# A change to a kernel

A Trainium2 kernel in raw Bass. Each change is traced through the code before it is run; then its result is given, and at the end why.

## The inputs

From the reference program:

~~~python
D_MODEL = 1024
BATCH = 1
SEQ = 512
DEPTH = 2
D_MIX = D_MODEL
A_WIDTH = D_MIX // 2
B_WIDTH = D_MIX - A_WIDTH
A_HEADS = 4
A_HEAD_DIM = A_WIDTH // A_HEADS
CHUNK = 128
B_HEADS = 4
B_VAL_DIM = B_WIDTH // B_HEADS
B_KEY_DIM = B_VAL_DIM // 2
QK_WIDTH = B_HEADS * B_KEY_DIM
GATE_RANK = 16
GATE_NORMALIZER = 16.0
N_IN = 2 * A_WIDTH + 2 * QK_WIDTH + 2 * B_WIDTH + 2 * GATE_RANK
D_FF = 2816
CONV_WIDTH = 3
EPS = 1e-6
kernel_name = "hybrid_gmlp_gla_convffn_encoder"
_drawn_inputs = setup_inputs
def setup_inputs(seed: int = 0) -> dict:
    key = jax.random.key(seed)
    ks = jax.random.split(key, 20)
    f32 = jnp.float32
    nrm = lambda k, shape, scale: jax.random.normal(k, shape, f32) * scale
    return {
        "x": nrm(ks[0], (BATCH, SEQ, D_MODEL), 1.0),
        "g_mix": 1.0 + nrm(ks[1], (DEPTH, D_MODEL), 0.02),
        "w_in": nrm(ks[2], (DEPTH, D_MODEL, N_IN), D_MODEL ** -0.5),
        "w_s": nrm(ks[3], (DEPTH, A_HEADS, CHUNK, CHUNK), CHUNK ** -0.5),
        "b_s": 1.0 + nrm(ks[4], (DEPTH, A_HEADS, CHUNK), 0.1),
        "ln_g": 1.0 + nrm(ks[5], (DEPTH, A_HEADS, A_HEAD_DIM), 0.02),
        "ln_b": nrm(ks[6], (DEPTH, A_HEADS, A_HEAD_DIM), 0.02),
        "w_gate_f": nrm(ks[7], (DEPTH, GATE_RANK, QK_WIDTH), GATE_RANK ** -0.5),
        "b_gate_f": nrm(ks[8], (DEPTH, QK_WIDTH), 0.1),
        "w_gate_b": nrm(ks[9], (DEPTH, GATE_RANK, QK_WIDTH), GATE_RANK ** -0.5),
        "b_gate_b": nrm(ks[10], (DEPTH, QK_WIDTH), 0.1),
        "g_gla": 1.0 + nrm(ks[11], (DEPTH, B_HEADS, B_VAL_DIM), 0.02),
        "w_out": nrm(ks[12], (DEPTH, D_MIX, D_MODEL), D_MIX ** -0.5),
        "g_ffn": 1.0 + nrm(ks[13], (DEPTH, D_MODEL), 0.02),
        "w_up": nrm(ks[14], (DEPTH, D_MODEL, 2 * D_FF), D_MODEL ** -0.5),
        "conv_w": nrm(ks[15], (DEPTH, CONV_WIDTH, 2 * D_FF), CONV_WIDTH ** -0.5),
        "conv_b": nrm(ks[16], (DEPTH, 2 * D_FF), 0.02),
        "w_down": nrm(ks[17], (DEPTH, D_FF, D_MODEL), D_FF ** -0.5),
        "g_final": 1.0 + nrm(ks[18], (D_MODEL,), 0.02),
    }
def setup_inputs(seed=0):
    import zlib
    import numpy as np
    out = dict(_drawn_inputs(seed))
    spreads = {}
    factors = {'ln_g': 4.7,
     'ln_b': 4.745,
     'b_gate_f': 3.6,
     'b_gate_b': 3.343,
     'g_gla': 5.315,
     'g_ffn': 2.988,
     'conv_b': 3.093,
     'g_final': 2.906}
    for name, (base, spread) in spreads.items():
        noise = np.random.default_rng([zlib.crc32(name.encode()), seed]).standard_normal(out[name].shape)
        drawn = base * np.exp(spread * noise) if base else spread * noise
        out[name] = __import__('jax').numpy.asarray(drawn.astype(out[name].dtype))
    for name, factor in factors.items():
        out[name] = (out[name] * factor).astype(out[name].dtype)
    return out
~~~

## The kernel

This version passes the check below. Parts that the changes do not touch are left out, as marked.

~~~python
from contextlib import ExitStack
import concourse.bass as bass
from concourse import mybir
F32 = mybir.dt.float32
F32R = mybir.dt.float32r
U32 = mybir.dt.uint32
ALU = mybir.AluOpType
AXIS = mybir.AxisListType
ACT = mybir.ActivationFunctionType
P = 128
D, S, DEPTH = 1024, 512, 2
KT = D // P
CH = S // P
HEADS, DK = 4, 64
# ... lines 15 to 17 left out
H = S // 2
# ... lines 19 to 39 left out
PART_QUADS = (range(0, FIRST_QUADS), range(FIRST_QUADS, FIRST_QUADS + KP), range(FIRST_QUADS + KP, QUADS))
# ... lines 41 to 58 left out
def unit_of(q, i):
    return QUAD_UNIT[q] + (FIRST_ORDER.index(i) if q == 0 else i)
# ... lines 61 to 76 left out
def wide(i, half):
    return N_WIDE + 2 * WIDE_ORDER.index(i) + half
SECOND = RING - 1
MIXER_LOADS = 5
LOADS = [MIXER_LOADS + 2 + FULL_PARTS * (2 if j == RING - 1 else 1) for j in range(RING)]
# ... lines 82 to 87 stand in the diff
        + ["ffn_spread"])
NSIDE = len(SIDE)
PAIRED = {f"score_{d}{h}": (2 * h + "fb".index(d) + 2) % RING for h in range(4) for d in "fb"}
PAIRED |= {f"z{t}": (t + 3) % RING for t in range(4)}
# ... lines 92 to 94 left out
X_GROUPS = ((0,), (1,), (2,), (3,), (4, 5), (6, 7))
W_PARTS = (slice(0, 2 * P), slice(2 * P, 4 * P), slice(4 * P, SLAB))
def encoder(nc, xT, slabs, rank_w, gate_w, gate_b, spatial_w, spatial_b, ln_gb, gains, gla_gain, conv, consts, outT):
    with ExitStack() as ctx:
        def sb(name, shape, dt=F32):
            return ctx.enter_context(nc.sbuf_tensor(name, shape, dt))
        def sem(name):
            return ctx.enter_context(nc.semaphore(name))
# ... lines 103 to 105 left out
        with (nc.sbuf_tensor("m_hi", [P, KP * 3 * H], F32R) as m_hi,
              nc.sbuf_tensor("m_lo", [P, KP * 3 * H], F32R) as m_lo):
# ... lines 108 to 132 left out
        rstdT = sb("rstdT", [P, S])
        ssq = sb("ssq", [P, S])
# ... lines 135 to 142 left out
        gains_sb = sb("gains_sb", [P, (2 * DEPTH + 1) * KT])
# ... lines 144 to 147 left out
        ones = ones_r[:, :].bitcast(F32)
        eps = sb("eps", [P, 1])
        std = sb("std", [P, CH])
        rstd = sb("rstd", [P, CH])
# ... lines 152 to 160 left out
        ident, after = (consts_sb[:, i * P:(i + 1) * P] for i in range(2))
        def slot(i, n=1):
            return arena[:, i * S:(i + n) * S]
        kT, qT = [slot(0), slot(1)], [slot(2), slot(3)]
        A = [slot(h) for h in range(4)]
        keT = [slot(4 + t) for t in range(4)]
        kend = [slot(c) for c in range(4)]
# ... lines 168 to 174 stand in the diff
        vb = [slot(16 + t) for t in range(4)]
        mt = vb
        state = arena[:, 20 * S:23 * S].rearrange("p (s d r e) -> p s d r e", s=3, d=2, r=2)
        z = [slot(i) for i in range(4)]
        t_raw, pair_raw = slot(2, 2)[:, 0:3 * H], slot(20, 2)
        t1_raw = mixer_sb[:, SLAB:2 * SLAB]
        m_pair_raw = [slot(16, 2), slot(18, 2), slot(20, 2), slot(16, 2)]
        m_raw, m1_raw = va[:, 0:3 * H], va[:, 2 * S:4 * S]
# ... lines 183 to 186 left out
        p5_copy, p1_copy, u2_copy = slot(20), slot(21), slot(22)
# ... lines 188 to 194 left out
        raw0, raw1, raw2 = [raw(0), slot(4, 2)], [raw(1), slot(6, 2)], [raw(2), mixer_sb[:, 0:SLAB]]
# ... lines 196 to 198 left out
        ffn_sq = [slot(0), slot(1)]
        acc = [ctx.enter_context(nc.psum_tensor(f"acc{i}", [P, S], F32)) for i in range(RING)]
# ... lines 201 to 206 left out
        ssq_part = side_banks[2][:, :]
        side_at = {name: i for i, name in enumerate(SIDE)}
        def side(name):
            return side_banks[PAIRED[name] if name in PAIRED else side_at[name] % RING]
        def half_bank(half, m):
            return acc[(m + 2 * half) % RING]
        last_sum = [acc[3], acc[2]]
        last_spread = [side_banks[1][:, HALVES[0]], side_banks[0][:, HALVES[1]]]
        def featT(hi, k):
            if k < 4:
                return (feat_hi if hi else feat_lo)[:, k * S:(k + 1) * S]
            return (feat2_hi if hi else feat2_lo)[:, (k - 4) * S:(k - 3) * S]
        def rank_part(lo):
            return rank_split[:, :].rearrange("p (k copy two r) -> p k copy two r", k=KT, copy=2, two=2)[:, :, :, lo, :]
        def rank_of(L):
            raw = rank_raw[:, bass.ds(L * RW, RW)].rearrange("p (k r) -> p k r", k=KT)
            return raw.unsqueeze(2).broadcast_to([P, KT, 2, 2 * RANK])
        def xg_out(m):
            return slot(12 + m)
# ... lines 226 to 235 left out
        side_ready = sem("side_ready")
        scored = [sem("scored_even"), sem("scored_odd")]
        o_summed = sem("o_summed")
        ones_set = sem("ones_set")
        rank_hi_done, rank_lo_done = sem("rank_hi_done"), sem("rank_lo_done")
        xg_hi_done, xg_ready = sem("xg_hi_done"), sem("xg_ready")
# ... lines 242 to 248 stand in the diff
        softplus_done, negative_done, cum_done = sem("softplus_done"), sem("negative_done"), sem("cum_done")
        total_done = sem("total_done")
        cum_exp_done = sem("cum_exp_done")
        end_exp_done = sem("end_exp_done")
# ... lines 253 to 269 left out
        final_done, out_stored = sem("final_done"), sem("out_stored")
        half_ready, x_half_done = sem("half_ready"), sem("x_half_done")
        sq_half_done, ssq_half_done = sem("sq_half_done"), sem("ssq_half_done")
# ... lines 273 to 278 left out
        s3_added = [sem(f"s3_added{i}") for i in range(2)]
        s4_added = [sem(f"s4_added{i}") for i in range(2)]
        s2_loaded = [sem(f"s2_loaded{i}") for i in range(2)]
        s2_added = [sem(f"s2_added{i}") for i in range(2)]
# ... lines 283 to 288 stand in the diff
                                                      sem("t_raw_done"))
        t_hi_done, t_ready = sem("t_hi_done"), sem("t_ready")
        t1_hi_done, t1_ready = sem("t1_hi_done"), sem("t1_ready")
        copied = sem("copied")
# ... lines 293 to 311 left out
        def load_x(eng, g):
            first, n = X_GROUPS[g][0], len(X_GROUPS[g])
# ... lines 314 to 318 left out
        def _(sp):
            def low_of(L, unit):
                sp.wait_ge(lo_done, L * NU + (unit + 1 + RING))
            def load_slab(L, n, j):
                sp.dma_start(raw(j), block_of(L * NS + n)).then_inc(raw_loaded[j], 16)
            def load_first(L, j):
                sp.wait_ge(lo_done, L * NU + (j + 1))
                load_slab(L, j, j)
            def load_wide(L):
                for t in range(2):
                    sp.wait_ge(z_ready[t], L * 2 + 2)
                sp.dma_start(two(wide_raw[2]), wide_block(L, 0)).then_inc(third_loaded, 16)
                low_of(L, N_VB + 1)
                sp.dma_start(two(wide_raw[0]), wide_block(L, 0)).then_inc(first_loaded, 16)
                low_of(L, N_VB + 3)
                sp.dma_start(two(wide_raw[1]), wide_block(L, 1)).then_inc(wide_loaded, 16)
                low_of(L, wide(S2_, 1))
                sp.wait_ge(s4_made, 16 * L + 16)
                sp.dma_start(two(wide_raw[2]), wide_block(L, 2)).then_inc(third_loaded, 16)
                low_of(L, wide(S4_, 1))
                sp.wait_ge(third_added, 48 * L + 48)
                sp.dma_start(two(wide_raw[1]), wide_block(L, 3)).then_inc(wide_loaded, 16)
# ... lines 341 to 348 left out
            def load_a21(L, q):
                sp.dma_start(raw1[PARITY[q]], block(L, q, 1)).then_inc(a21_loaded[PARITY[q]], 16)
            def load_a11(L, q):
                sp.dma_start(raw0[PARITY[q]], block(L, q, 0)).then_inc(a11_loaded[PARITY[q]], 16)
            def load_a12(L, q):
                sp.dma_start(raw2[PARITY[q]], block(L, q, 2)).then_inc(a12_loaded[PARITY[q]], 16)
            def load_a22(L, q):
                sp.dma_start(raw(3), block(L, q, 3)).then_inc(a22_loaded, 16)
            def load_s2(L, q):
                sp.dma_start(s2_raw[PARITY[q]], block(L, q, 0)).then_inc(s2_loaded[PARITY[q]], 16)
            def load_down(L, d, m):
                source = block_of(L * NS + (DOWN_SLAB[d] + m))
                if d and m < SECOND:
                    sp.dma_start(second[m], source).then_inc(second_loaded[m], 16)
                else:
                    sp.dma_start(raw(m % RING), source).then_inc(raw_loaded[m % RING], 16)
            def load_first_part(L):
# ... lines 366 to 373 left out
                sp.dma_start(raw(2), block(L, 0, 2)).then_inc(a12_again, 16)
# ... lines 375 to 378 left out
                sp.wait_ge(t1_ready, (L * 2 + 2) * KP)
                sp.wait_ge(t_raw_done, (L * 2 + 2) * KP)
# ... lines 381 to 409 left out
            def load_next_first(L, d):
                first = PART_QUADS[d][-1] + 1
# ... lines 412 to 416 left out
            def load_quads(L, d):
                first, last = PART_QUADS[d][0], PART_QUADS[d][-1]
# ... lines 419 to 470 left out
            sp.dma_start(rank_raw[:, 0:DEPTH * RW], rank_w).then_inc(rank_loaded, 16)
            load_first(0, 2)
            load_first(0, 3)
            with sp.Fori(0, DEPTH) as L:
                with sp.If(L > 0):
                    for j in range(RING):
                        load_first(L, j)
                with sp.If(L < 1):
                    sp.dma_start(consts_sb[:, :], consts).then_inc(vec_loaded, 16)
                    sp.dma_start(gla_sb[:, :], gla_gain).then_inc(vec_loaded, 16)
                    sp.dma_start(conv_sb[:, :], conv).then_inc(vec_loaded, 16)
                    sp.dma_start(gate_b_sb[:, :], gate_b).then_inc(vec_loaded, 16)
                for dst, src in (
                        (gate_sb[:, :], gate_w[bass.ds(L, 1), :, :].rearrange("o p n -> (o p) n")),
                        (spatial_sb[:, :], spatial_w[bass.ds(L, 1), :, :].rearrange("o p n -> (o p) n")),
                        (spatial_b_sb[:, :], spatial_b[bass.ds(L, 1), :].broadcast_to([P, HEADS * P])),
                        (ln_sb[:, :], ln_gb[bass.ds(L, 1), :].broadcast_to([P, 2 * HEADS * P]))):
                    sp.dma_start(dst, src).then_inc(par_loaded, 16)
# ... lines 489 to 492 left out
                load_first_part(L)
                for d in range(1, LAST + 1):
                    load_quads(L, d)
# ... lines 496 to 506 stand in the diff
        @block.gpsimd
        def _(pool):
            pool.memset(ones, 1.0).then_inc(ones_set, 1)
# ... lines 510 to 537 left out
            def combine(L, k):
# ... lines 539 to 544 left out
                pool.tensor_tensor(t2, b22, t1, ALU.add).then_inc(t2_done, 1)
                pool.wait_ge(t2_done, (2 * L + 1) * KP + (k + 1))
                pool.tensor_tensor(t_raw[:, H:2 * H], b11, t2, ALU.subtract)
                pool.tensor_tensor(t_raw[:, 2 * H:3 * H], b21, t2, ALU.subtract).then_inc(t_raw_done, 1)
            def combine_first(L, k):
# ... lines 550 to 556 left out
                pool.tensor_tensor(t2, b22, t1, ALU.add).then_inc(t2_done, 1)
                pool.wait_ge(t2_done, 2 * L * KP + (k + 1))
                pool.tensor_tensor(m_raw[:, H:2 * H], b11, t2, ALU.subtract)
                pool.tensor_tensor(m_raw[:, 2 * H:3 * H], b21, t2, ALU.subtract).then_inc(t_raw_done, 1)
            def begin_s2(L):
                pool.wait_ge(third_loaded, 32 * L + 16)
                pool.dma_start(two(wide_raw[2]), wide_block(L, 2), accum_op=ALU.add).then_inc(third_added, 16)
            def end_s2(L):
                pool.wait_ge(third_added, 48 * L + 16)
                pool.dma_start(two(wide_raw[2]), wide_block(L, 3), accum_op=ALU.add).then_inc(third_added, 16)
            def wide_s3(L):
                low_done(L * NU + wide(A11_, 1))
                pool.dma_start(two(wide_raw[0]), wide_block(L, 2), accum_op=ALU.add).then_inc(s3_made, 16)
            def wide_s4(L):
                low_done(L * NU + wide(A12_, 1))
                pool.wait_ge(third_added, 48 * L + 32)
                pool.dma_start(wide_raw[1], wide_raw[2], accum_op=ALU.add).then_inc(s4_made, 16)
            def wide_s1(L):
                pool.wait_ge(third_loaded, 32 * L + 32)
                pool.dma_start(two(wide_raw[2]), wide_block(L, 3), accum_op=ALU.add).then_inc(third_added, 16)
# ... lines 577 to 610 left out
            def add_s1(L, q):
                has_come(a21_loaded, L, q)
                pool.dma_start(raw1[PARITY[q]], block_of(L * NS + QUAD_SLAB[q] + 3),
                               accum_op=ALU.add).then_inc(s1_added[PARITY[q]], 16)
            def add_s2(L, q):
                has_come(s2_loaded, L, q)
                has_come(s1_added, L, q)
                pool.dma_start(s2_raw[PARITY[q]], raw1[PARITY[q]], accum_op=ALU.add).then_inc(s2_added[PARITY[q]], 16)
            def add_s3(L, q):
                low_done(L * NU + unit_of(q, A11_))
                pool.dma_start(raw0[PARITY[q]], block_of(L * NS + QUAD_SLAB[q] + 1),
                               accum_op=ALU.add).then_inc(s3_added[PARITY[q]], 16)
            def add_s4(L, q):
                low_done(L * NU + unit_of(q, A12_))
                has_come(s2_added, L, q)
                pool.dma_start(raw2[PARITY[q]], s2_raw[PARITY[q]], accum_op=ALU.add).then_inc(s4_added[PARITY[q]], 16)
            def first_s4(L):
                has_come(s2_added, L, 0)
                pool.wait_ge(a12_again, 16 * (L + 1))
                pool.dma_start(raw(2), s2_raw[PARITY[0]], accum_op=ALU.add).then_inc(s4_added[PARITY[0]], 16)
# ... lines 631 to 648 left out
            for L in range(DEPTH):
# ... lines 650 to 675 left out
                for d in range(LAST + 1):
# ... lines 677 to 680 left out
                    for m in range(KT):
                        if d == LAST and m == RING:
                            break
                        low(L, DOWN_UNIT[d] + m, second[m] if d and m < SECOND else raw(m % RING))
                        if d < LAST and m == 3:
                            add_s1(L, last + 1)
# ... lines 687 to 692 stand in the diff
                w = slice(j * SLAB, (j + 1) * SLAB)
                act.activation(w_hi[:, w], w_raw[:, w], ACT.Copy).then_inc(hi_done, 1)
            def gain_hi(m, r, n=S):
                act.activation(xg_hi[:, bass.ds(m * S, n)], x[:, bass.ds(m * S, n)], ACT.Copy,
                               scale=gains_sb[:, bass.ds(r * KT + m, 1)]).then_inc(xg_hi_done, 1)
            def square(m, r, buffer, of=sq):
                act.activation(of[buffer], x[:, bass.ds(m * S, S)], ACT.Square).then_inc(sq_done, 1)
            def emit(m, j, r, x_count, final_norm_after, of=sq):
# ... lines 701 to 707 left out
                if final_norm_after:
                    with act.If(r < 2 * DEPTH):
                        gain_hi(m, r)
            def root(name, done, count, r_ap, scale, n):
                act.wait_ge(side_ready, count)
                act.activation(r_ap, side(name)[:, 0:n], ACT.Sqrt, bias=eps[:, 0:1], scale=scale).then_inc(done, 1)
            act.dma_start(gains_sb[:, :], gains).then_inc(gains_loaded, 16)
# ... lines 715 to 718 left out
            def rank_hi(L):
                act.activation(rank_part(0), rank_of(L), ACT.Copy).then_inc(rank_hi_done, 1)
# ... lines 721 to 725 left out
            def split_part(j, part):
# ... lines 727 to 731 left out
                act.activation(w_hi[:, w], w_raw[:, w],
                               ACT.Copy).then_inc(hi_part[j] if part < 2 else hi_done, 1)
# ... lines 734 to 759 left out
            with act.Fori(0, DEPTH) as L:
                def acc_at(n):
                    act.wait_ge(acc_ready, L * NU + n)
                def side_wait(name):
                    act.wait_ge(side_ready, L * NSIDE + (side_at[name] + 1))
                def high(unit, source):
                    act.wait_ge(acc_ready, L * NU + (unit_before(unit) + 1))
                    act.activation(weights(unit)[0], source, ACT.Copy).then_inc(hi_done, counted(unit))
# ... lines 768 to 770 left out
                def high_value(s):
                    acc_at(s + 1)
                    act.wait_ge(raw_loaded[s], 16 * (L * LOADS[s]) + 16 * 2)
                    act.activation(weights(N_VB + s)[0], raw(s), ACT.Copy).then_inc(hi_done, counted(N_VB + s))
# ... lines 775 to 777 left out
                def high_after_values(i, half, here, made, each, group):
                    act.wait_ge(group_used, L * 3 + group)
                    act.wait_ge(made, 16 * each * L + 16)
                    act.activation(weights(wide(i, half))[0], wide_raw[here][:, half * SLAB:(half + 1) * SLAB],
                                   ACT.Copy).then_inc(hi_done, 1)
# ... lines 783 to 789 left out
                def first_high(k):
                    act.wait_ge(t_raw_done, L * 2 * KP + (k + 1))
                    act.activation(m_hi[:, k * 3 * H:(k + 1) * 3 * H], m_raw, ACT.Copy,
                                   scale=-1.0).then_inc(t_hi_done, 1)
# ... lines 794 to 805 left out
                for t in range(4):
# ... lines 807 to 810 left out
                    act.activation(softplus[t], softplus[t], ACT.Exp, scale=-1.0).then_inc(softplus_done, 1)
                high_value(3)
                first_high(1)
                for t in range(CH):
                    act.wait_ge(softplus_done, L * 12 + (2 * t + 2))
                    act.activation(softplus[t], softplus[t], ACT.Ln, bias=ones[:, 0:1]).then_inc(softplus_done, 1)
# ... lines 817 to 868 left out
                def high_gated(h):
                    side_wait(f"turned{h}")
                    act.activation(featT(True, h), side(f"turned{h}")[:, :], ACT.Copy,
                                   scale=gla_sb[:, bass.ds(L * HEADS + h, 1)]).then_inc(feat_hi_done, 1)
# ... lines 873 to 914 left out
                act.activation(o_std[:, :], o_sum[:, :], ACT.Sqrt, bias=eps[:, 0:1],
                               scale=1.0 / P).then_inc(o_std_done, 1)
# ... lines 917 to 939 left out
                def t_high(k):
# ... lines 941 to 943 left out
                    act.activation(t_hi[:, k * 3 * H:(k + 1) * 3 * H], t_raw, ACT.Copy,
                                   scale=-1.0).then_inc(t_hi_done, 1)
                def out_gain(m):
# ... lines 947 to 951 left out
                    act.activation(y[m % 2][:, 0:n], x[:, m * S:m * S + n], ACT.Copy,
                                   scale=gains_sb[:, bass.ds((L * 2 + 1) * KT + m, 1)]).then_inc(gain_copied, 1)
# ... lines 954 to 1007 left out
                def quad_step(d, q):
                    first, last = PART_QUADS[d][0], PART_QUADS[d][-1]
# ... lines 1010 to 1136 left out
                act.activation(ln_std[:, 0:1], ones[:, 0:1], ACT.Sqrt)
                for m in range(KT):
                    if m in TAIL:
                        with act.If(L < DEPTH - 1):
# ... lines 1141 to 1143 left out
            def square_half(half, m):
                n = half * len(TAIL) + TAIL.index(m)
                act.wait_ge(x_half_done, n + 1)
                if half == 0:
                    act.wait_ge(ssq_added, 2 * DEPTH * KT + m - 1)
                act.activation(sq[m % 2][:, HALVES[half]], x[:, m * S:(m + 1) * S][:, HALVES[half]],
                               ACT.Square).then_inc(sq_half_done, 1)
            def root_half(half):
                c = slice(half * CH // 2, (half + 1) * CH // 2)
# ... lines 1153 to 1164 stand in the diff
                w = bass.ds(m * S, S)
                dve.wait_ge(xg_hi_done, r * KT + m + 1)
                dve.scalar_tensor_tensor(out=xg_lo[:, w], in0=x[:, w], scalar=gains_sb[:, bass.ds(r * KT + m, 1)],
                                         in1=xg_hi[:, w].bitcast(F32), op0=ALU.mult,
                                         op1=ALU.subtract).then_inc(xg_ready, 1)
            def add_square(m, r, buffer, of=sq):
                dve.wait_ge(sq_done, r * KT + m + 1)
                if m == 0:
                    dve.tensor_copy(ssq_part, of[buffer]).then_inc(ssq_added, 1)
                else:
                    dve.wait_ge(ssq_added, r * KT + m)
                    dve.tensor_tensor(ssq_part if m < KT - 1 else ssq[:, :], ssq_part, of[buffer],
                                      ALU.add).then_inc(ssq_added, 1)
            def token_scale(r):
                dve.wait_ge(stdT_done, r + 1)
                dve.reciprocal(rstdT[:, :], rstdT[:, :]).then_inc(rstdT_done, 1)
            def token_scale_on_partitions(L):
                dve.wait_ge(std_done, L + 1)
                dve.reciprocal(rstd[:, :], std[:, :]).then_inc(rstd_done, 1)
# ... lines 1184 to 1203 left out
            with dve.Fori(0, DEPTH) as L:
                def acc_at(n):
                    dve.wait_ge(acc_ready, L * NU + n)
                def side_wait(name):
                    dve.wait_ge(side_ready, L * NSIDE + (side_at[name] + 1))
# ... lines 1209 to 1212 left out
                dve.tensor_tensor(rankT[:, :], side("rankT")[:, :], rstdT[:, :],
                                  ALU.mult).then_inc(rankT_done, 1)
                with dve.If(L < DEPTH - 1):
                    rank_lo(L + 1)
                for t in range(2):
                    acc_at(N_K + t + 1)
                    dve.tensor_tensor(kT[t], acc[t][:, :], rstdT[:, :], ALU.mult).then_inc(kT_done, 1)
                def first_low(k):
                    w = slice(k * 3 * H, (k + 1) * 3 * H)
                    dve.wait_ge(t_hi_done, L * 2 * KP + (k + 1))
                    dve.scalar_tensor_tensor(out=m_lo[:, w], in0=m_raw, scalar=-1.0, in1=m_hi[:, w].bitcast(F32),
                                             op0=ALU.mult, op1=ALU.subtract).then_inc(t_ready, 1)
                for t in range(2):
                    acc_at(N_Q + t + 1)
                    dve.scalar_tensor_tensor(out=qT[t], in0=acc[2 + t][:, :], scalar=DK ** -0.5, in1=rstdT[:, :],
                                             op0=ALU.mult, op1=ALU.mult).then_inc(qT_done, 1)
# ... lines 1229 to 1236 left out
                for t in range(4):
                    dve.wait_ge(softplus_done, L * 12 + (8 + t + 1))
                    dve.wait_ge(negative_done, L * 4 + (t + 1))
                    for c in range(CH):
                        first, last = c * P, (c + 1) * P - 1
                        w = slice(first, last + 1) if t < 2 else slice(last, first - 1 if c else None, -1)
                        dve.tensor_tensor_scan(side(f"z{t}")[:, w], side(f"z{t}")[:, w], softplus[t][:, w], 0.0,
                                               ALU.add, ALU.subtract).then_inc(cum_done, 1)
                first_low(2)
                dve.wait_ge(qT_done, L * 2 + 2)
                for t in range(4):
                    dve.wait_ge(cum_exp_done, L * 12 + (3 * t + 2))
                    dve.tensor_tensor(qd[t], qd[t], qT[t % 2], ALU.mult).then_inc(qk_done, 1)
                    dve.tensor_tensor(ki[t], ki[t], kT[t % 2], ALU.mult).then_inc(qk_done, 1)
                first_low(3)
                for t in range(4):
                    dve.wait_ge(end_exp_done, L * 16 + 4 * (t + 1))
                    dve.tensor_tensor(keT[t], side(f"z{t}")[:, :], kT[t % 2], ALU.mult).then_inc(keT_done, 1)
# ... lines 1255 to 1257 left out
                def add_va(t, products, before, n):
# ... lines 1259 to 1261 left out
                    dve.tensor_tensor(vt, vt, acc[2 + t % 2][:, :], ALU.add).then_inc(va_added, 1)
                def add_g(t, products, bank):
                    acc_at(N_WIDE + 2 * products)
                    dve.wait_ge(kept, L * 8 + 8)
                    dve.scalar_tensor_tensor(out=g[t], in0=acc[bank][:, :], scalar=-1.0, in1=g[t],
                                             op0=ALU.mult, op1=ALU.subtract).then_inc(g_added, 1)
# ... lines 1268 to 1275 left out
                for s in range(1, 3):
                    side_wait(f"state{s}")
                    dve.wait_ge(state_done, L * 9 + (1 + 4 * (s - 1)))
                    for dr in range(4):
                        chunk = s if dr < 2 else CH - 1 - s
                        dve.scalar_tensor_tensor(out=state[:, s, dr // 2, dr % 2, :],
# ... lines 1282 to 1284 left out
                                                 op0=ALU.mult, op1=ALU.add).then_inc(state_done, 1)
# ... lines 1286 to 1454 left out
                def first_rest():
# ... lines 1456 to 1463 left out
                    for t, bank, copy, added in ((1, 1, p5_copy, c22_added), (0, 0, p1_copy, c21_added)):
                        dve.scalar_tensor_tensor(out=y_of[:, 1, :, t, :], in0=halves(acc[bank][:, :]), scalar=-1.0,
                                                 in1=halves(copy), op0=ALU.mult, op1=ALU.subtract).then_inc(added, 1)
                    scale(0, 1)
                def scale(q, j):
                    for added in ((c21_added, c22_added) if j % 2 else (c11_added, c12_added)):
                        dve.wait_ge(added, quad_at(q) + 1)
                    dve.tensor_tensor(y[j], y[j], rstdT[:, :], ALU.mult).then_inc(scaled[j], 1)
                def taps(q, j):
                    coef = ((L * FT + (2 * q + j // 2)) * 2 + j % 2) * 4
                    dve.wait_ge(centred[j], quad_at(q) + 1)
                    for tap, to, of in ((0, z[j][:, 1:S], y[j][:, 0:S - 1]),
                                        (2, z[j][:, 0:S - 1], y[j][:, 1:S])):
                        dve.scalar_tensor_tensor(out=to, in0=of,
                                                 scalar=conv_sb[:, bass.ds(coef + tap, 1)], in1=to,
                                                 op0=ALU.mult, op1=ALU.add).then_inc(tapped[j], 1)
                        dve.wait_ge(tapped[j], quad_at(q) * 2 + (tap // 2 + 1))
                def gate(q, b):
                    dve.wait_ge(silu_made[b], quad_at(q) + 1)
                    dve.tensor_tensor(gated[b], silu_of[b], z[2 * b + 1], ALU.mult).then_inc(gate_made[b], 1)
# ... lines 1484 to 1577 left out
                def last_down(m):
                    down_add(DOWN_UNIT[LAST], m)
                    if m in TAIL:
                        gain_lo(m, L * 2 + 2)
                    add_square(m, L * 2 + 2, m % 2)
                    if m not in TAIL:
                        with dve.If(L < DEPTH - 1):
                            gain_lo(m, L * 2 + 2)
                for m in range(KT):
                    if m in TAIL:
                        with dve.If(L < DEPTH - 1):
                            last_down(m)
                    else:
                        last_down(m)
            def add_half(half, m):
                w = HALVES[half]
# ... lines 1594 to 1616 stand in the diff
                dve.wait_ge(side_ready, DEPTH * NSIDE + 2 * half + 2)
# ... lines 1618 to 1636 stand in the diff
            def three(out, w_pair, a_pair, first, last):
                (wh, wl), (ah, al) = w_pair, a_pair
                pe.matmul(out, wh, ah, start=first, stop=False)
                pe.matmul(out, wh, al, start=False, stop=False)
# ... lines 1641 to 1648 left out
            def project(j, source, blocks=KT, ready=None, unit=None):
                for k in range(blocks):
                    if ready is not None:
                        pe.wait_ge(ready[0], ready[1] + (k + 1))
                    last = three(acc[j][:, :], w_block(j, k * P) if unit is None else weights(unit, k * P, P),
# ... lines 1654 to 1666 left out
            def token_sums(name, r):
# ... lines 1668 to 1671 left out
                last.then_inc(side_ready, 1)
            def keep_busy(products):
                for _ in range(products):
                    pe.matmul(side_banks[3][:, 0:P], ones, ones, start=True, stop=True)
            def spread(name, d):
                pe.matmul(side(name)[:, :], ones[:, :], d, start=True, stop=True).then_inc(side_ready, 1)
# ... lines 1678 to 1680 left out
            for L in range(DEPTH):
# ... lines 1682 to 1720 left out
                last.then_inc(side_ready, 1)
# ... lines 1722 to 1734 left out
                def values():
                    for n, s in enumerate(VALUE_ORDER):
                        slab_wait(N_VB + s)
                        for kk in range(2):
                            k = 2 * s + kk
                            first, last_k = n == 0 and kk == 0, n == RING - 1 and kk == 1
# ... lines 1741 to 1790 left out
                def score_pair(pair):
# ... lines 1792 to 1795 left out
                    for c in range(CH):
                        early, late = slice(c * P, c * P + DK), slice(c * P + DK, (c + 1) * P)
                        every = slice(c * P, (c + 1) * P)
# ... lines 1799 to 1892 left out
                def product(bank, unit, moving, first, pairs=range(KP), ready=None):
                    slab_wait(unit)
                    for k in pairs:
                        if ready is not None:
                            pe.wait_ge(*ready(k))
                        for r in range(2):
# ... lines 1899 to 1901 left out
                            pe.matmul(out, wh, xh, start=(first and k == 0 and r == 0), stop=False,
                                      skip_group_check=True)
                            pe.matmul(out, wh, xl, start=False, stop=False, skip_group_check=True)
                            last = pe.matmul(out, wl, xh, start=False, stop=(k == KP - 1),
                                             skip_group_check=True)
# ... lines 1907 to 1944 left out
                def up_products(d, q):
                    quads = L * QUADS + q
                    own, other = bank_of(q)
# ... lines 1948 to 1967 left out
                def down_products(d, tiles):
# ... lines 1969 to 1972 left out
                    own, other = bank_of(PART_QUADS[d][-1])
# ... lines 1974 to 1981 left out
                    for k, j in order:
# ... lines 1983 to 1987 left out
                        last = three(acc[j][:, :], weights(n + j, k * P, P), feat(k), k == 0, k == blocks - 1)
# ... lines 1989 to 1995 left out
                for d in range(LAST + 1):
# ... lines 1997 to 1999 left out
                    down_products(d, KT if d < LAST or L < DEPTH - 1 else TAIL[0])
            def half_tile(half, m, blocks):
                j, w = m % RING, HALVES[half]
                n = (DEPTH - 1) * NU + DOWN_UNIT[LAST] + m
                if half == 0:
                    pe.wait_ge(lo_done, n + 1 + RING)
                pe.wait_ge(x_done, (DEPTH - 1) * NX + 3 * KT + m + 2 * half - RING + 1 + RING)
                for k in blocks:
                    last = three(half_bank(half, m)[:, w], w_block(j, k * P), (feat(k)[0][:, w], feat(k)[1][:, w]),
                                 k == 0, k == KT - 1)
# ... lines 2010 to 2024 stand in the diff
            half_tile(1, TAIL[0], every)
            half_tile(1, TAIL[1], every[:2])
            token_sums_half(0)
            half_tile(1, TAIL[1], every[2:])
            spread_half(0)
            keep_busy(6)
            token_sums_half(1)
            keep_busy(6)
            spread_half(1)
def kernel(x, g_mix, w_in, w_s, b_s, ln_g, ln_b, w_gate_f, b_gate_f, w_gate_b, b_gate_b,
           g_gla, w_out, g_ffn, w_up, conv_w, conv_b, w_down, g_final):
    import numpy as np
    import concourse.bacc as bacc
    from concourse.bass_utils import run_bass_kernel_spmd
    ins = [np.asarray(a) for a in (x, g_mix, w_in, w_s, b_s, ln_g, ln_b, w_gate_f, b_gate_f, w_gate_b, b_gate_b,
# ... lines 2040 to 2043 left out
    def channel_major(w, rows, col):
        t = len(rows) // P
        out = np.zeros((P, SLAB), f32)
        out[:, :t * P] = w[rows.start:rows.stop, col:col + P].reshape(t, P, P).transpose(1, 0, 2).reshape(P, t * P)
# ... lines 2048 to 2051 left out
    def token_major(w, s, col):
        return w[2 * s * P:2 * (s + 1) * P, col:col + S].reshape(2, P, S).transpose(1, 0, 2).reshape(P, SLAB)
    def wide_major(w, odd, half, col):
        rows = w.reshape(KP, 2, P, -1)[2 * half:2 * half + 2, odd, :, col:col + S]
# ... lines 2056 to 2060 left out
    every = range(0, D)
# ... lines 2062 to 2069 left out
        for first in range(FIRST_TILES - KT, FT, KT):
# ... lines 2071 to 2105 left out
~~~

## The check

Each version is built for the chip and then run in the instruction-level simulator with its race detector on. The run must end, and the outputs must be finite and agree with the reference within bounds. A version can fail by a data race, a semaphore race, a deadlock, NaN or inf, wrong values, a read of memory that it has not written, or a refusal by the build. The simulator fills memory that was never written with NaN and refuses most reads of bytes that still belong to an earlier tile. The race detector takes semaphore waits and drains, with what follows from them, as order. Queue order serves between TensorE's matmuls and transposes, except in the row-tile case below; on another engine it does not order a compute instruction's write after an earlier compute instruction's read, whatever the distance. It also counts as data races, when nothing orders them, two engines on one PSUM bank and 32-partition quadrant, reads included; two matmuls from different row tiles of one tiling mode into one bank and quadrant; and two Pool instructions in which different Q7 cores both read or both write the same 16 partitions, the cores being counted from each operand's start partition. A wait on an engine's compute instruction covers its earlier compute instructions. Most reads of SBUF or PSUM bytes last written under another tensor's name are refused, padding included.

## Change 1, to the kernel above

~~~diff
--- before.py
+++ after.py
@@ -82,6 +82,7 @@
 COPIES = 4
 HALVES = (slice(0, S // 2), slice(S // 2, S))
 TAIL = (KT - 2, KT - 1)
+POOL_FINAL = ((KT - 2, KT - 1), (KT - 4, KT - 3))
 SIDE = (["rankT", "spread", "sum"]
         + [f"keys{c}" for c in range(4)] + [f"state{s}" for s in range(3)]
         + [f"mix{h}" for h in range(4)] + [f"turned{h}" for h in range(4)]
@@ -168,7 +169,6 @@
         osq = keT
         softplus = [slot(12 + t) for t in range(4)]
         qd = [slot(8 + t) for t in range(4)]
-        diag = slot(11)
         ki = [slot(12 + t) for t in range(4)]
         g = ki
         sq = [slot(12 + i) for i in range(8)]
@@ -242,7 +242,6 @@
         sq_done, ssq_added = sem("sq_done"), sem("ssq_added")
         std_done, rstd_done = sem("std_done"), sem("rstd_done")
         stdT_done, rstdT_done = sem("stdT_done"), sem("rstdT_done")
-        diag_done = sem("diag_done")
         kT_done, qT_done = sem("kT_done"), sem("qT_done")
         rankT_done = sem("rankT_done")
         z_ready = [sem("z_ready_even"), sem("z_ready_odd")]
@@ -283,6 +282,7 @@
         a12_again, gain_copied = sem("a12_again"), sem("gain_copied")
         first_loaded, wide_loaded, third_loaded = sem("first_loaded"), sem("wide_loaded"), sem("third_loaded")
         third_added, s3_made, s4_made = sem("third_added"), sem("s3_made"), sem("s4_made")
+        half_scaled, half_spread, pool_final = sem("half_scaled"), sem("half_spread"), sem("pool_final")
         kept, va_added, g_added = sem("kept"), sem("va_added"), sem("g_added")
         second_loaded = [sem(f"second_loaded{m}") for m in range(SECOND)]
         pair_scaled, t1_raw_done, t2_done, t_raw_done = (sem("pair_scaled"), sem("t1_raw_done"), sem("t2_done"),
@@ -496,11 +496,14 @@
                     load_downs(L, d)
             def store(half, first, n):
                 w = HALVES[half]
-                sp.wait_ge(final_done, half * KT + first + n)
+                if first in POOL_FINAL[half]:
+                    sp.wait_ge(pool_final, 2 * half + 2)
+                else:
+                    sp.wait_ge(final_done, half * (KT - 2) + first + n - (2 if first > POOL_FINAL[half][0] else 0))
                 sp.dma_start(outT[first * P:(first + n) * P, w].rearrange("(k p) s -> p k s", p=P),
                              slot(12 + first, n).rearrange("p (k s) -> p k s", k=n)[:, :, w]
                              ).then_inc(out_stored, 16)
-            stores = [(0, m, 2) for m in range(0, KT, 2)] + [(1, 0, 2), (1, 2, 2), (1, 4, 2), (1, 6, 1), (1, 7, 1)]
+            stores = [(0, m, 2) for m in (0, 2, 6, 4)] + [(1, 0, 2), (1, 4, 2), (1, 2, 2), (1, 6, 1), (1, 7, 1)]
             for half, first, n in stores:
                 store(half, first, n)
             sp.wait_ge(out_stored, 16 * len(stores))
@@ -687,6 +690,13 @@
                         if d < LAST and m == 5:
                             add_s2(L, last + 1)
                 low_slabs(at + NU - RING, at + NU)
+            for half in range(2):
+                for n, m in enumerate(POOL_FINAL[half]):
+                    out = xg_out(m)[:, HALVES[half]]
+                    pool.wait_ge(half_scaled, 2 * half + n + 1)
+                    if n == 0:
+                        pool.wait_ge(half_spread, half + 1)
+                    pool.tensor_tensor(out, out, rstdT[:, HALVES[half]], ALU.mult).then_inc(pool_final, 1)
         @block.scalar
         def _(act):
             def split_hi(j):
@@ -1153,12 +1163,26 @@
                 act.wait_ge(side_ready, DEPTH * NSIDE + 2 * half + 1)
                 act.activation(std[:, c], last_sum[half][:, c], ACT.Sqrt, bias=eps[:, 0:1],
                                scale=1.0 / D).then_inc(std_done, 1)
+            def scale_half(half, m):
+                col = 2 * DEPTH * KT + m
+                act.activation(xg_out(m)[:, HALVES[half]], x[:, m * S:(m + 1) * S][:, HALVES[half]], ACT.Copy,
+                               scale=gains_sb[:, col:col + 1]).then_inc(half_scaled, 1)
+            def copy_spread(half):
+                act.wait_ge(side_ready, DEPTH * NSIDE + 2 * half + 2)
+                act.activation(rstdT[:, HALVES[half]], last_spread[half], ACT.Copy).then_inc(half_spread, 1)
             square_half(0, TAIL[0])
             square_half(0, TAIL[1])
+            act.wait_ge(ssq_half_done, 1)
+            for m in POOL_FINAL[0]:
+                scale_half(0, m)
             square_half(1, TAIL[0])
             root_half(0)
+            for m in POOL_FINAL[1]:
+                scale_half(1, m)
             square_half(1, TAIL[1])
+            copy_spread(0)
             root_half(1)
+            copy_spread(1)
         @block.vector
         def _(dve):
             def gain_lo(m, r):
@@ -1594,23 +1618,16 @@
                 dve.wait_ge(half_ready, half * len(TAIL) + TAIL.index(m) + 1)
                 x_half = x[:, m * S:(m + 1) * S][:, w]
                 dve.tensor_tensor(x_half, x_half, half_bank(half, m)[:, w], ALU.add).then_inc(x_half_done, 1)
-            def add_square_half(half, m):
+            def add_square_half(half):
                 w = HALVES[half]
-                n = half * len(TAIL) + TAIL.index(m)
-                dve.wait_ge(sq_half_done, n + 1)
-                if n == 0:
+                dve.wait_ge(sq_half_done, 2 * half + 1)
+                if half == 0:
                     dve.wait_ge(ssq_added, (2 * DEPTH + 1) * KT - 2)
-                total_sq = ssq if m == TAIL[1] else ssq_part
-                dve.tensor_tensor(total_sq[:, w], ssq_part[:, w], sq[m % 2][:, w], ALU.add).then_inc(ssq_half_done, 1)
-            def diagonal(half):
+                dve.tensor_tensor(ssq[:, w], ssq_part[:, w], sq[TAIL[0] % 2][:, w], ALU.add).then_inc(ssq_half_done, 1)
+            def last_scale(half):
                 c = slice(half * CH // 2, (half + 1) * CH // 2)
                 dve.wait_ge(std_done, DEPTH + half + 1)
                 dve.reciprocal(rstd[:, c], std[:, c]).then_inc(rstd_done, 1)
-                dve.wait_ge(rstd_done, DEPTH + half + 1)
-                dve.tensor_tensor(diag[:, HALVES[half]].rearrange("p (c i) -> p c i", c=CH // 2),
-                                  ident.unsqueeze(1).broadcast_to([P, CH // 2, P]),
-                                  rstd[:, c].unsqueeze(2).broadcast_to([P, CH // 2, P]),
-                                  ALU.mult).then_inc(diag_done, 1)
             def finish(half, m):
                 w = HALVES[half]
                 col = 2 * DEPTH * KT + m
@@ -1618,19 +1635,20 @@
                 dve.scalar_tensor_tensor(out=xg_out(m)[:, w], in0=x[:, m * S:(m + 1) * S][:, w],
                                          scalar=gains_sb[:, col:col + 1], in1=last_spread[half],
                                          op0=ALU.mult, op1=ALU.mult).then_inc(final_done, 1)
-            for half, m in ((0, TAIL[0]), (0, TAIL[1]), (1, TAIL[0])):
-                add_half(half, m)
-                add_square_half(half, m)
-            diagonal(0)
+            own = [[m for m in range(KT) if m not in POOL_FINAL[half]] for half in range(2)]
+            add_half(0, TAIL[0])
+            add_square_half(0)
+            add_half(0, TAIL[1])
+            add_half(1, TAIL[0])
+            add_square_half(1)
+            last_scale(0)
             add_half(1, TAIL[1])
-            finish(0, 0)
-            add_square_half(1, TAIL[1])
-            for m in range(1, 4):
+            for m in own[0][:4]:
                 finish(0, m)
-            diagonal(1)
-            for m in range(4, KT):
+            last_scale(1)
+            for m in own[0][4:]:
                 finish(0, m)
-            for m in range(KT):
+            for m in own[1]:
                 finish(1, m)
         @block.tensor
         def _(pe):
@@ -2010,15 +2028,23 @@
                 if blocks[-1] == KT - 1:
                     last.then_inc(half_ready, 1)
             def token_sums_half(half):
-                pe.wait_ge(ssq_half_done, 2 * half + 2)
-                for c in range(half * CH // 2, (half + 1) * CH // 2):
-                    last = pe.matmul(last_sum[half][:, c:c + 1], ssq[:, c * P:(c + 1) * P], ones[:, 0:1],
+                chunks = range(half * CH // 2, (half + 1) * CH // 2)
+                pe.wait_ge(ssq_half_done, half + 1)
+                for c in chunks:
+                    pe.matmul(last_sum[half][:, c:c + 1], ssq[:, c * P:(c + 1) * P], ones[:, 0:1],
+                              start=True, stop=False, skip_group_check=True)
+                pe.wait_ge(sq_half_done, 2 * half + 2)
+                for c in chunks:
+                    last = pe.matmul(last_sum[half][:, c:c + 1], sq[TAIL[1] % 2][:, c * P:(c + 1) * P], ones[:, 0:1],
+                                     start=False, stop=True, skip_group_check=True)
+                last.then_inc(side_ready, 1)
+            def spread_half(half):
+                pe.wait_ge(rstd_done, DEPTH + half + 1)
+                for i in range(CH // 2):
+                    c = half * CH // 2 + i
+                    last = pe.matmul(last_spread[half][:, i * P:(i + 1) * P], rstd[:, c:c + 1].broadcast_to([P, P]), ident,
                                      start=True, stop=True)
                 last.then_inc(side_ready, 1)
-            def spread_half(half):
-                pe.wait_ge(diag_done, half + 1)
-                pe.matmul(last_spread[half], ones[:, :], diag[:, HALVES[half]],
-                          start=True, stop=True).then_inc(side_ready, 1)
             every = list(range(KT))
             half_tile(0, TAIL[0], every)
             half_tile(0, TAIL[1], every)
~~~

### Trace

**Step 1. The hunks in order.**
- `POOL_FINAL = ((6,7),(4,5))`: tiles that Pool finishes, per half.
- `diag = slot(11)` and `diag_done` are removed.
- `half_scaled`, `half_spread` and `pool_final` are new semaphores.
- SP `store`: new thresholds on `final_done` and `pool_final`, and a new store order.
- Pool: four in-place multiplies of `xg_out(m)` by `rstdT` halves.
- ACT: `scale_half` (x to `xg_out`), `copy_spread` (PSUM `last_spread` to `rstdT`), and a wait on `ssq_half_done`.
- DVE: `add_square_half` once per half, `last_scale` without the diagonal, `finish` only for `own` tiles, and a new order.
- PE: `token_sums_half` in two phases into `last_sum`, and `spread_half` with `rstd` broadcast as stationary against `ident`.

**Step 2. Store counts.** `own[0]` = 0..5, so `final_done` runs 1..6. `own[1]` = 0,1,2,3,6,7, so it runs 7..12. Half 0 waits for 2, 4 and 6 at first = 0, 2, 4. First = 6 waits for `pool_final` 2. Half 1 waits for 8 at first = 0, `pool_final` 4 at first = 4, 10 at first = 2, then 6+6+1-2 = 11 and 6+7+1-2 = 12. Each matches the producer's count, and 9 stores give the final 144.

**Step 3. Removed diagonal.** `diag_done` had one printed waiter, the old `spread_half`, and it goes too. The new one waits `rstd_done` at `DEPTH + half + 1`, which `last_scale` increments. The matmul gives out[m,n] = sum over k of rstd[k] * ident[k,n] = rstd[n], the same spread as before. All operands are SBUF and the output is PSUM.

**Step 4. Does the new order deadlock?**
- DVE: `add_half(0,6)` gives `x_half_done` 1, ACT squares, and `sq_half_done` 1 releases `add_square_half(0)`.
- DVE `add_half(0,7)` releases the second square. `add_half(1,6)` releases the third, and `sq_half_done` 3 meets `2*half + 1` for half 1.
- `root_half(0)` needs `side_ready` +1. PE needs `ssq_half_done` 1 and `sq_half_done` 2, both available.
- `last_scale(0)` follows, then `add_half(1,7)` gives `x_half_done` 4. The fourth square, `copy_spread(0)` and `root_half(1)` follow in turn.
- PE's sequence gives `side_ready` +1, +2, +3, +4 as sums, spread, sums, spread.

No cycle appears.

**Step 5. Banks of the tail.** `half_bank` is `acc[(m + 2 * half) % RING]`. `LOADS` and the four-entry index use of `acc` agree with RING = 4. Half 0 uses acc[2] for m = 6 and acc[3] for m = 7. Half 1 uses acc[0] and acc[1]. `last_sum = [acc[3], acc[2]]`, so `token_sums_half(0)` writes acc[3], the bank of tile (0,7).

Question: is `add_half(0,7)`, which reads `half_bank(0,7)` = acc[3], finished before that write? The first phase now waits `pe.wait_ge(ssq_half_done, half + 1)`, that is 1. DVE issues `add_half(0, TAIL[0])`, `add_square_half(0)`, then `add_half(0, TAIL[1])`. The increment to 1 belongs to `add_square_half(0)`, which stands before the read of acc[3]. PE's wait on `sq_half_done` 2, which would imply `x_half_done` 2, stands after the first-phase matmuls.

**Step 6. Can another PE wait supply that order?** Between `half_tile(0,7)` and `token_sums_half(0)` come `half_tile(1,6)` and the first blocks of `half_tile(1,7)`. They wait `x_done` at 3*KT + m + 2*half + 1 within the last layer. For (1,7) that is 3*KT + 10, four `x_done` increments' bank offset included. The printed `add_half` increments `x_half_done`, not `x_done`, so this cannot cover `add_half(0,7)`. `lo_done` is waited only for half 0.

The old code waited `ssq_half_done` 2, which followed `add_half(0,7)`. The new count loses that edge. A matmul write to acc[3] columns 0 and 1 is therefore unordered with a DVE read of acc[3] columns 0..255: a shared bank and overlapping bytes.

For half 1 the bank is acc[2], and `ssq_half_done` 2 follows `add_half(0,6)`, so that one is ordered.

**Step 7. The spread's two readers.** `copy_spread(0)` on ACT waits `side_ready` DEPTH*NSIDE + 2, then reads `last_spread[0]` = side_banks[1]. `finish(0,0)` on DVE waits the same count and reads the same view as `in1`. Does anything order them? ACT's preceding wait is `x_half_done` 4, from `add_half(1,7)`, before every finish. DVE meets a later ACT increment only at `last_scale(1)`, after finishes 0..3.

So four DVE reads are unordered with the ACT read on one bank, all quadrants. The Trainium skill's PSUM page says ScalarE and VectorE reads of one bank and quadrant at once raise `PSUM_COLLISION`, reads against reads included. The check counts this as a data race.

For half 1, `copy_spread(1)` and `finish(1,m)` on side_banks[0] likewise share only the `side_ready` +4 wait.

**Step 8. Accumulation in `token_sums_half`.** For half 0 the issue order is c=0 start, c=1 start, c=0 without start, c=1 without start. All outputs are in acc[3]. The PSUM page says a `first_mm` matmul clears the written-bits of the whole 2 KiB bank in its quadrants.

The start at c=1 clears column 0's bit. The later start=False at c=0 then overwrites column 0, leaving only the `sq[1]` sum of tile 7, without the seven tiles in `ssq`. Column 1 accumulates properly. `skip_group_check=True` silences the group check. Chunks 0 and 2 would get a mean square about eight times too small, hence finite but wrong outputs. This is a second, separate fault, seen only when values are compared.

**Step 9. Pool and `rstdT`.** ACT writes `rstdT` after `side_ready`, which follows `rstd_done`, hence follows all DVE reads in `scale(q, j)`. Pool waits `half_spread` and `half_scaled` before its multiply. All operands are SBUF fp32 on the same partitions, in place, each tile by one instruction. `half_scaled` 1, 2, 3, 4 match (0,6), (0,7), (1,4), (1,5) in ACT order. Tile 6 and 7 half-0 values of x are final, since ACT waited `x_half_done` 2 for them. Some earlier accesses to slots 16 to 19 are in omitted lines, so nothing is concluded about them.

**Step 10. Slots 12 and 13.** With `sq[1]` = slot 13, `finish(0,1)` writes its half 0 only after `side_ready` +2, when PE's read of that half is over. `finish(1,1)` is behind +4. These close.

**Step 11. Ranking.** The races on acc[3] (step 6) and on side_banks[1] and [0] (step 7) have no ordering edge on any schedule, so the race detector should report during the run. The lost partial sums of step 8 would appear only in the final comparison. The forecast is a data race, with wrong values behind it.

Verdict before the run: it fails with a data race (chance of passing: 2 in 100).

### Result

The version failed with a data race.

~~~text
PsumBankConflict: PSUM bank conflict (core 0): PE WRITE(acc3) and the earlier DVE READ(acc3) both use PSUM bank 3, partitions 0-31, and nothing orders them: the earlier instruction is DVE instruction #921 and engine PE is only synchronized with DVE instructions through #920.
Prior Instruction I-7110 : DVE TensorTensor wait:S[half_ready]>=2 out=[dt.float32@x_set+3584:[[4096, 128], [1, 256]]] in=[dt.float32@x_set+3584:[[4096, 128], [1, 256]], dt.float32@acc3_set:[[512, 128], [1, 256]]] op=AluOpType.add  update:S[x_half_done]++1
Current Instruction I-14388 :  PE Matmult wait:S[ssq_half_done]>=1 out=[dt.float32@acc3_set:[[512, 128], [1, 1]]] in=[dt.float32@ones_r_set:[[128, 128], [1, 1]], dt.float32@ssq_set:[[512, 128], [1, 128]]] start_tensor_calc=True stop_tensor_calc=False tile_size=(128, 128) tile_position=(0, 0) 
~~~

## Trying a fix

Step 6 found this race: DVE #921 is `add_half(0, 7)`, whose increment makes `x_half_done` 2, while PE at `ssq_half_done` 1 covers DVE only through #920, `add_square_half(0)`. PE needs `x_half_done` 2. Steps 7 and 8 name two further faults, mended here: shared spread banks and a second bank-clearing start.

~~~diff
--- before.py
+++ after.py
@@ -1632,5 +1632,5 @@
                 w = HALVES[half]
                 col = 2 * DEPTH * KT + m
-                dve.wait_ge(side_ready, DEPTH * NSIDE + 2 * half + 2)
+                dve.wait_ge(half_spread, half + 1)
                 dve.scalar_tensor_tensor(out=xg_out(m)[:, w], in0=x[:, m * S:(m + 1) * S][:, w],
                                          scalar=gains_sb[:, col:col + 1], in1=last_spread[half],
@@ -2030,8 +2030,9 @@
             def token_sums_half(half):
                 chunks = range(half * CH // 2, (half + 1) * CH // 2)
+                pe.wait_ge(x_half_done, 2)
                 pe.wait_ge(ssq_half_done, half + 1)
                 for c in chunks:
                     pe.matmul(last_sum[half][:, c:c + 1], ssq[:, c * P:(c + 1) * P], ones[:, 0:1],
-                              start=True, stop=False, skip_group_check=True)
+                              start=(c == chunks[0]), stop=False, skip_group_check=True)
                 pe.wait_ge(sq_half_done, 2 * half + 2)
                 for c in chunks:
~~~

`x_half_done` 2 orders both tile reads before the sums reuse acc[3] and acc[2]. One start per bank leaves the other column's bit clear, so it overwrites once and then accumulates. Waiting for `half_spread` puts every `finish` after the ACT read of its bank and keeps `side_ready` by transitivity. No cycle arises: `copy_spread(0)` needs only `add_half(1, 7)` from DVE, which precedes the finishes. The main risk left is an omitted user of slots 16 to 19. Chance of passing: 86 in 100.

The patched version passed the check.

The run confirms that the three edits together pass; the patched version was not run on a chip. None of the three was tested alone. The patch cures the fault. It gives up any overlap of `finish` with the `copy_spread` of its half, and half 1's repeated wait adds nothing. "`copy_spread(0)` needs only `add_half(1, 7)` from DVE" is false: `spread_half(0)` also waits for `rstd_done` from `last_scale(0)`, which is issued earlier, so no cycle follows.

## Why change 1 failed

The rule is the Trainium skill's PSUM page, and the checker applies it: a TensorE write and a VectorE access to one bank and quadrant must not coincide. Before the change the wait for `ssq_half_done` 2 protected these lines, because that increment came from an instruction after the read.

On a chip an overlap raises `PSUM_COLLISION` and can give wrong data. `half_tile(1, TAIL[0], every)` and two blocks stand between, so an overlap may be rare. That is timing, not order, and was not run.

The trace in hindsight. The forecast before the run was right. Steps 5 and 6 decided it and hold.

Bank indices in step 5 rest on RING being 4, whose defining line is left out; the message confirms it for this pair.

The failing run stopped before it could settle steps 7 and 8, and no run showed either fault by itself. By the code and the PSUM page both are real. The patched version has neither: `finish` waits for `half_spread`, so ACT has read the bank first, and `start=(c == chunks[0])` leaves one bit-clearing matmul per bank among the sums.

Step 9 left earlier accesses to slots 16 to 19 open on left-out lines. The check of the patched version, which keeps one half of each of those tiles on ACT and Pool, reported nothing there.

To carry over. When a wait is lowered to an earlier count so that a matmul can start sooner, list what the old count also covered, above all the last reader of the PSUM bank being reused. When a sum is split into interleaved accumulation groups in one bank and quadrant, keep the groups to disjoint columns and allow `start` only on the first matmul there, or zero the region first and use no `start`. When a second engine starts to read a PSUM bank in a quadrant that another engine reads, order its read against the first reader's.
